# A change to a kernel

A Trainium2 kernel in Tile for eight cores. Each change is traced through the code before it is run; then its result is given, and at the end why.

## The inputs

From the reference program:

~~~python
D_MODEL = 1024
BATCH = 1
SEQ = 1024
DEPTH = 1
N_MIXERS = 3
CHUNK = 64
Q_BLOCK = 128
RMS_EPS = 1e-6
LN_EPS = 1e-5
CONV_WIDTH = D_MODEL
CONV_K = 31
FOX_HEAD_DIM = 64
FOX_HEADS = D_MODEL // FOX_HEAD_DIM
FOX_WIDTH = FOX_HEADS * FOX_HEAD_DIM
SSM_WIDTH = D_MODEL
SSM_GROUP = 16
SSM_GROUPS = SSM_WIDTH // SSM_GROUP
SSM_STATE = 64
DT_MIN = 1e-3
DT_MAX = 1e-1
N_CONV_LAYERS = len(range(0, DEPTH, N_MIXERS))
N_FOX_LAYERS = len(range(1, DEPTH, N_MIXERS))
N_SSM_LAYERS = len(range(2, DEPTH, N_MIXERS))
kernel_name = "interleaved_conv_fox_s5_trunk"
~~~

The reference program's inputs, by name, type and shape, before any split over the cores:

~~~text
x: bfloat16 [1, 1024, 1024]
norm_g: bfloat16 [1, 1024]
a_w_in: bfloat16 [1, 1024, 3072]
a_conv_w: bfloat16 [1, 31, 1024]
a_conv_b: bfloat16 [1, 1024]
a_ln_g: bfloat16 [1, 1024]
a_ln_b: bfloat16 [1, 1024]
a_w_out: bfloat16 [1, 1024, 1024]
b_w_in: bfloat16 [0, 1024, 4112]
b_f_bias: bfloat16 [0, 16]
b_q_norm: bfloat16 [0, 64]
b_k_norm: bfloat16 [0, 64]
b_w_out: bfloat16 [0, 1024, 1024]
c_w_in: bfloat16 [0, 1024, 2048]
c_log_dt: bfloat16 [0, 64]
c_a_re: bfloat16 [0, 64, 64]
c_a_im: bfloat16 [0, 64, 64]
c_b_re: bfloat16 [0, 64, 64, 16]
c_b_im: bfloat16 [0, 64, 64, 16]
c_c_re: bfloat16 [0, 64, 16, 64]
c_c_im: bfloat16 [0, 64, 16, 64]
c_d: bfloat16 [0, 1024]
c_w_glu: bfloat16 [0, 1024, 1024]
c_b_glu: bfloat16 [0, 1024]
c_w_out: bfloat16 [0, 1024, 1024]
~~~

## The kernel

This version passes the check below.

~~~python
from contextlib import ExitStack
import numpy as np
import ml_dtypes
import concourse.bass as bass
from concourse import mybir
from concourse.masks import make_identity
from concourse.libnrt import PhysicalAddress, logical_to_physical_core_id, get_dma_mask_from_physical
BF = mybir.dt.bfloat16
F32 = mybir.dt.float32
ACTF = mybir.ActivationFunctionType
ALU = mybir.AluOpType
ET = mybir.EngineType
SYNC_CLASS = mybir.DependencyClass.Sync
SYNC_REASON = mybir.DependencyReason.DATA
GROUP = [list(range(8))]
AXES = ("core_a", "core_b", "hbm")
D = 1024
KT = 8
TAPS = 31
PIECES = ((0,), (1,), (2,), (3,), (4,), (5,), (6,), (7,))
ND = 5
NT = 4 * TAPS
DEPTH = 6
QUARTERS = (0, 2, 1, 3)
PARTS = (64, 32, 32)
RMS_EPS = 1e-6
LN_EPS = 1e-5
def input_shard_spec():
    return {
        "a_conv_w": (None, None, AXES),
        "a_conv_b": (None, AXES),
    }
def const_table():
    sel = np.zeros((128, 2, 8 * ND), np.float32)
    for g in range(4):
        for tap in range(TAPS):
            for half in range(2):
                j = 30 - tap + g + 4 * half
                if j < 8 * ND:
                    sel[g * TAPS + tap, half, j] = 1.0
    chan = np.zeros((128, 16), np.float32)
    chan[np.arange(128), np.arange(128) % 16] = 1.0
    grp = np.zeros((128, 4), np.float32)
    for g in range(4):
        grp[g * TAPS:(g + 1) * TAPS, g] = 1.0
    rep = np.zeros((128, 128), np.float32)
    for g in range(4):
        rep[np.arange(TAPS), g * TAPS + np.arange(TAPS)] = 1.0
    pad = np.zeros((128, 256 - 148 - 16 * ND), np.float32)
    return np.concatenate([sel.reshape(128, -1), chan, grp, rep, pad], axis=1).astype(ml_dtypes.bfloat16)
def peers(arm):
    node = arm.node_id_4
    me = arm.logical % 8
    base = arm.logical - me
    src = logical_to_physical_core_id(arm.logical, node)
    res = []
    for r in range(8):
        d = logical_to_physical_core_id(base + r, node)
        res.append((PhysicalAddress.from_phys(d, node_id=node), get_dma_mask_from_physical(src, d)))
    return me, res
def near_far(res):
    near = [r for r in range(1, 8) if res[r][1] == 0xffff]
    return near, [r for r in range(1, 8) if r not in near]
def runs(ranks):
    spans = []
    for r in ranks:
        if spans and spans[-1][1] == r:
            spans[-1][1] = r + 1
        else:
            spans.append([r, r + 1])
    return spans
def kernel(tc, ins, outs):
    nc = tc.nc
    out = outs[0][0].rearrange("(s h) k -> s h k", h=8)
    x = ins["x"][0].rearrange("(s h) k -> h s k", h=8)
    w_in = ins["a_w_in"][0].rearrange("(kt k) n -> k kt n", k=128)
    w_out2 = ins["a_w_out"][0].rearrange("(b p h) n -> h p b n", p=128, h=2)
    w_out4 = ins["a_w_out"][0].rearrange("(b p h) n -> h p b n", p=128, h=4)
    PSUM = bass.MemoryType.PSUM
    ctab = nc.inline_tensor(const_table(), name="ctab")
    V, S, P, T = nc.vector, nc.scalar, nc.gpsimd, nc.tensor
    sync = nc.sync
    with ExitStack() as stack:
        p = stack.enter_context(tc.tile_pool(name="s", bufs=1))
        ps = stack.enter_context(tc.tile_pool(name="ps", bufs=1, space=PSUM))
        stack.enter_context(tc.manual_schedule(engines={ET.PE, ET.Activation, ET.DVE, ET.SP, ET.Pool}))
        def bank(i, name, shape, dt=F32):
            return ps.tile(shape, dt, tag=f"b{i}", name=name)
        def sb(name, shape, dt=BF):
            return p.tile(shape, dt, name=name)
        xo = sb("xo", [128, D])
        wab = [sb(f"wab{i}", [128, n, 2, 128]) for i, n in enumerate((4, 2, 2))]
        ws = [sb(f"ws{kt}", [128, 4, 2, 32]) for kt in range(KT)]
        wg = [sb(f"wg{i}", [128, D]) for i in range(KT)]
        wo = sb("wo", [128, 8, D])
        ct = sb("ct", [128, 256])
        par = sb("par", [8, 128])
        cw = sb("cw", [128, 128])
        grow = sb("grow", [128, D + 128])
        gall = sb("gall", [128, D + 128])
        cbias = gall[:, 0:128]
        lng = gall[:, 128:]
        lnb = sb("lnb", [128, D])
        row0 = sb("row0", [128, 128])
        V.memset(cw[:], 0.0)
        V.memset(lnb[:], 0.0)
        identf = sb("identf", [128, 128], F32)
        make_identity(nc, identf[:])
        ident = sb("ident", [128, 128])
        V.tensor_copy(ident[:], identf[:])
        ident = ident[:]
        V.memset(grow[:], 0.0)
        V.memset(row0[:], 0.0)
        V.memset(row0[0:1, :], 1.0)
        for arm in tc.SwitchCoreId([ET.SP], n=128):
            me = arm.logical % 8
            for i in range(2):
                sync.dma_start(out=xo[:, 512 * i:512 * i + 512], in_=x[me, :, 512 * i:512 * i + 512])
            for i, (k0, k1) in enumerate(((0, 4), (4, 6), (6, 8))):
                for a in range(2):
                    if (i, a) == (0, 1):
                        sync.dma_start(out=par[:], in_=ins["norm_g"][0].rearrange("(r c) -> r c", r=8))
                    sync.dma_start(out=wab[i][:, :, a, :], in_=w_in[:, k0:k1, a * D + me * 128:a * D + me * 128 + 128])
                if i == 0:
                    sync.dma_start(out=lnb[0:1, :], in_=ins["a_ln_b"][0:1, :])
                    sync.dma_start(out=ct[:], in_=ctab[:, :])
            rows = grow[:].rearrange("(q p) n -> q p n", p=32)[:, 0]
            sync.dma_start(out=rows[:, 0:128], in_=ins["a_conv_b"][0:1, :].broadcast_to([4, 128]))
            sync.dma_start(out=rows[:, 128:], in_=ins["a_ln_g"][0:1, :].broadcast_to([4, D]))
        S.preload_act_table_set("sigmoid_and_others")
        sel = ct[:, 0:16 * ND].rearrange("p (h j) -> p h j", h=2)
        chan = ct[:, 16 * ND:16 + 16 * ND]
        rep = ct[:, 20 + 16 * ND:148 + 16 * ND]
        hn = [sb(f"hn{i}", [128, 8, len(q), 128]) for i, q in enumerate(PIECES)]
        rall = sb("rall", [128, 8, 1], F32)
        recv = [sb(f"recv{i}", [128, 8, n]) for i, n in enumerate(PARTS)]
        G = sb("G", [128, 8, D])
        cc = stack.enter_context(tc.collective(replica_groups=GROUP, shared_outs=[t[:] for t in hn + recv + [rall, G]], sems=20))
        P.dma_start(out=cw[0:TAPS, :], in_=ins["a_conv_w"][0])
        mhalf = sb("mhalf", [128, 1], F32)
        V.memset(mhalf[:], -0.5)
        uT = [sb(f"uT{o}", [128, 2, 132]) for o in range(4)]
        for o in range(4):
            V.memset(uT[o][:, :, 0:4], 0.0)
        bd = sb("bd", [128, KT, 12, 16])
        V.memset(bd[:, :, 0:4, :], 0.0)
        V.memset(bd[:, :, 8:12, :], 0.0)
        def cols_of(ap, m):
            if m < 4:
                return ap.rearrange("k (b p h) -> k h b p", p=128, h=2)[:, 0, m]
            return ap.rearrange("k (b p h) -> k h b p", p=128, h=4)[:, 1 if m < 6 else 3, m % 2]
        warm = bank(7, "warm", [128, 1, 128])
        def warm_up(n, dst=warm):
            for _ in range(n):
                T.matmul(dst[:, 0, :], lhsT=ident, rhs=ident, start=True, stop=True)
        warm_up(13)
        hnp = [sb(f"hno{i}", [128, n, 128]) for i, n in enumerate((1, 1, 2, 2, 2))]
        hno = [hnp[0][:, 0], hnp[1][:, 0]] + [hnp[kt // 2 + 1][:, kt % 2] for kt in range(2, 8)]
        xT = [bank(t, f"xT{i}", [128, n, 128], BF) for i, (t, n) in enumerate(((0, 1), (1, 1), (2, 2), (3, 2), (5, 2)))]
        for kt in range(KT):
            T.transpose(xT[kt if kt < 2 else kt // 2 + 1][:, 0 if kt < 2 else kt % 2, :], xo[:, kt * 128:(kt + 1) * 128], ident)
            if kt == 3:
                warm_up(1)
        for i in range(5):
            (V.tensor_copy if i % 2 else S.copy)(hnp[i][:], xT[i][:])
        def all_gather(i):
            inc = cc.remote_dma_broadcast_einops(
                hn[i][:].rearrange("k r t s -> k r (t s)"), hno[i],
                remote_sem=cc.sems[i], repeat="R P F -> S P R F")
            cc.wait_inc(cc.sems[i], inc, acquire=[hn[i][:]])
        for i in range(5):
            all_gather(i)
        parT = bank(6, "parT", [128, 8], BF)
        T.transpose(parT[:], par[:], ident[0:8, 0:8])
        prm = sb("prm", [128, 8], F32)
        V.tensor_copy(prm[:], parT[:])
        nt = [bank(4 + i, f"nt{i}", [128, 2, 128]) for i in range(2)]
        def ln_bias(ms):
            for m in ms:
                i = T.matmul(nt[m // 2][:, m % 2, :], lhsT=cols_of(lnb[:], m), rhs=row0[:], start=(m % 2 == 0), stop=False, skip_group_check=True)
            return i
        warm_up(6)
        ln_bias(range(4))
        ss = sb("ss", [128, 2], F32)
        sq = sb("sq", [128, D])
        def scale_w(kt):
            src = wab[max(kt // 2 - 1, 0)][:, kt if kt < 4 else kt % 2].rearrange("k a (j o) -> k o a j", o=4)
            if kt in (0, 3):
                V.tensor_scalar(out=ws[kt][:], in0=src, scalar1=prm[:, kt:kt + 1], scalar2=None, op0=ALU.mult)
            else:
                S.activation(out=ws[kt][:], in_=src, func=ACTF.Copy, scale=prm[:, kt:kt + 1])
        z = [bank(i, f"z{i}", [128, 8, 64]) for i in range(4)]
        def in_proj(i, os=range(4), phs=range(8)):
            for t, kt in enumerate(PIECES[i]):
                for o in os:
                    for ph in phs:
                        T.matmul(z[o][:, ph], lhsT=hn[i][:, ph, t, :], rhs=ws[kt][:, o].rearrange("k a j -> k (a j)"),
                                 start=(kt == 0 and ph == 0), stop=(kt == 7), skip_group_check=True)
        cwp = bank(6, "cwp", [128, 128])
        cw4 = sb("cw4", [128, 128])
        for kt in range(4):
            scale_w(kt)
        V.scalar_tensor_tensor(out=sq[:, 512:], in0=xo[:, 512:], scalar=1.0 / D, in1=xo[:, 512:], op0=ALU.mult, op1=ALU.mult,
                               accum_out=ss[:, 1:2])
        in_proj(0, range(1))
        T.matmul(cwp[:], lhsT=rep, rhs=cw[:], start=True, stop=True)
        in_proj(0, range(1, 4))
        S.copy(cw4[0:NT, :], cwp[0:NT, :])
        grp = sb("grp", [128, 4], F32)
        V.tensor_copy(grp[:], ct[:, 16 + 16 * ND:20 + 16 * ND])
        for g in range(4):
            V.tensor_scalar(out=bd[0:NT, :, 4 + g, :].rearrange("p (o b) c -> p o b c", b=2),
                            in0=cw4[0:NT, :].rearrange("p (c b o) -> p o b c", b=2, o=4),
                            scalar1=grp[0:NT, g:g + 1], scalar2=None, op0=ALU.mult)
        S.activation(out=sq[:, 0:512], in_=xo[:, 0:512], func=ACTF.Square, scale=D ** -0.5, accum_out=ss[:, 0:1])
        rs = sb("rs", [128, 1], F32)
        V.tensor_scalar(out=rs[:], in0=ss[:, 0:1], scalar1=ss[:, 1:2], scalar2=RMS_EPS, op0=ALU.add, op1=ALU.add)
        rr = sb("rr", [128, 1], F32)
        P.tensor_tensor(out=rr[:], in0=rs[:], in1=mhalf[:], op=ALU.pow)
        inc = cc.remote_dma_broadcast_einops(rall[:].rearrange("p r o -> p r o"), rr[:], remote_sem=cc.sems[8], repeat="R P F -> S P R F")
        cc.wait_inc(cc.sems[8], inc, acquire=[rall[:]])
        rb = sb("rb", [128, 1])
        V.tensor_copy(rb[:], rr[:])
        for i in range(5, 8):
            all_gather(i)
        in_proj(1)
        tps = bank(6, "tps", [128, KT, 8 * ND])
        for b in range(KT):
            for half in range(2):
                T.matmul(tps[:, b, :], lhsT=bd[0:NT, b, 4 - 4 * half:12 - 4 * half].rearrange("p g c -> p (g c)"),
                         rhs=sel[0:NT, half, :], start=(b + half == 0), stop=(half == 1), skip_group_check=True)
        toep = sb("toep", [128, KT * ND, 8])
        V.tensor_copy(toep[:].rearrange("p a b -> p (a b)"), tps[:].rearrange("p a b -> p (a b)"))
        hg = sb("hg", [128, KT, 128])
        def scale_own(kt):
            S.activation(out=hg[:, kt, :], in_=hno[kt], func=ACTF.Copy, scale=prm[:, kt:kt + 1])
        for kt in range(5):
            scale_own(kt)
        scale_w(4)
        scale_w(5)
        in_proj(2)
        rqp = bank(7, "rqp", [128, 128])
        T.matmul(rqp[:], lhsT=rb[:].broadcast_to([128, 128]), rhs=ident, start=True, stop=True)
        rqb = sb("rqb", [128, 128])
        S.copy(rqb[:], rqp[:])
        scale_w(6)
        scale_w(7)
        for kt in range(5, 8):
            scale_own(kt)
        for i in range(3, 5):
            in_proj(i)
        W = [sb(f"W{o}", [128, 2 * ND, 16, 8]) for o in range(4)]
        gx = [sb(f"gx{i}", [128, 2, 128]) for i in range(4)]
        def build(eng, o, i0=0, i1=2 * ND):
            eng.tensor_tensor(out=W[o][:, i0:i1], in0=toep[:, 10 * o + i0:10 * o + i1, None, :].broadcast_to([128, i1 - i0, 16, 8]),
                              in1=chan[:, None, :, None].broadcast_to([128, i1 - i0, 16, 8]), op=ALU.mult)
        def gate_rows(i):
            V.tensor_tensor(out=gx[i][:], in0=hg[:, 2 * i:2 * i + 2, :], in1=rqb[:, None, :].broadcast_to([128, 2, 128]), op=ALU.mult)
        build(V, 0, 0, ND)
        for t in [wg[i // 2][:, 512 * (i % 2):512 * (i % 2) + 1] for i in range(DEPTH)]:
            V.tensor_copy(t, W[0][:, 0, 0, 0:1])
        build(V, 0, ND)
        for o in QUARTERS[1:]:
            build(P, o)
        for i in range(2):
            gate_rows(i)
        V.stream_shuffle(gall[:].bitcast(F32), grow[:].bitcast(F32), [0] * 32)
        for i in range(2, 4):
            gate_rows(i)
        chain = []
        def load(**kw):
            i = sync.dma_start(**kw)
            if len(chain) >= DEPTH:
                tc.add_manual_dep(i.ins, chain[-DEPTH].ins.name, mybir.DependencyInfo(SYNC_CLASS, SYNC_REASON), reason="few loads in flight")
            chain.append(i)
        def load_gate(i, h):
            load(out=wg[i][:, 512 * h:512 * h + 512], in_=w_in[:, i, 2 * D + 512 * h:2 * D + 512 * h + 512])
        for i in range(2 * KT - 1):
            load_gate(i // 2, i % 2)
        zr = [sb(f"zr{o}", [128, 8, 64]) for o in range(4)]
        th = [sb(f"th{o}", [128, 8, 32]) for o in range(4)]
        u = [sb(f"u{o}", [128, 8, 32]) for o in range(4)]
        send = [sb(f"send{i}", [128, 8, n]) for i, n in enumerate(PARTS)]
        sgT = [sb(f"sgT{i}", [128, 2, 128]) for i in range(4)]
        st = sb("st", [128, 3, 6], F32)
        mv = sb("mv", [128, 2], F32)
        y = [sb(f"y{n}", [128, 256]) for n in range(4)]
        def send_cols(i):
            inc = cc.remote_dma_broadcast_einops(recv[i][:], send[i][:], remote_sem=cc.sems[9 + i], rearrange="R P S F -> S P R F")
            cc.wait_inc(cc.sems[9 + i], inc, acquire=[recv[i][:]])
        zg = {0: bank(6, "zg0", [128, 2, 128]), 2: bank(7, "zg2", [128, 2, 128])}
        first = (0, 4, 6)
        def gate(kt, ms):
            for m in ms:
                T.matmul(zg7[:] if m == 7 else zg[m // 2][:, m % 2, :], lhsT=cols_of(wg[kt][:], m), rhs=gx[kt // 2][:, kt % 2],
                         start=(kt == 0 and (m % 2 == 0 or m == 7)), stop=(kt == KT - 1), skip_group_check=True)
        def gate_silu(i):
            S.activation(out=sgT[i][:], in_=zg[i][:], func=ACTF.Silu)
        def z_scale(o):
            V.tensor_tensor(out=zr[o][:], in0=z[o][:], in1=rall[:].broadcast_to([128, 8, 64]), op=ALU.mult)
        def sigmoid(o):
            S.activation(out=th[o][:], in_=zr[o][:, :, 32:], func=ACTF.Sigmoid)
        def glu(o):
            V.tensor_tensor(out=u[o][:], in0=th[o][:], in1=zr[o][:, :, 0:32], op=ALU.mult)
        cvp = [None] * 4
        def u_transpose(o):
            cvp[o] = bank(o, f"cv{o}", [128, 4, 128])
            pt = cvp[o][:, 2:4]
            for b in range(2):
                T.matmul(pt[:, b, :], lhsT=u[o][:].rearrange("p h (c b) -> p (h c) b", b=2)[:, :, b], rhs=ident,
                         start=(b == 0), stop=True, skip_group_check=True)
        def u_copy(o):
            S.copy(uT[o][:, :, 4:], cvp[o][:, 2:4])
        cv = [None] * 4
        def conv(o, bs=range(2)):
            cv[o] = cvp[o][:, 0:2].rearrange("p b (c h) -> p b c h", h=8)
            for b in bs:
                for d in range(ND):
                    h = 6 if d == ND - 1 else 8
                    i = T.matmul(cv[o][:, b, :, 0:h], lhsT=uT[o][:, b, 4 - d:132 - d], rhs=W[o][:, b * ND + d, :, 0:h],
                                 start=(b == 0 and d == 0), stop=(d == ND - 1), skip_group_check=True)
            return i
        def conv_out(o):
            if o % 2 == 0:
                dst = send[0][:].rearrange("p h (c b t) -> p t h c b", b=2, t=2)[:, o // 2]
            else:
                dst = send[1 + o // 2][:].rearrange("p h (c b) -> p h c b", b=2)
            return V.tensor_tensor(out=dst, in0=cv[o].rearrange("p b c h -> p h c b"),
                            in1=cbias.rearrange("p (c b o) -> p o c b", b=2, o=4)[:, o, None].broadcast_to([128, 8, 16, 2]), op=ALU.add)
        a, b, c, d = QUARTERS
        def last_pieces(o, ks=(5, 6, 7)):
            for i in ks:
                in_proj(i, [o])
        last_pieces(a, (5, 6))
        last_pieces(b, (5,))
        in_proj(6, [b], range(6))
        last_pieces(a, (7,))
        z_scale(a)
        sigmoid(a)
        in_proj(6, [b], range(6, 8))
        last_pieces(b, (7,))
        z_scale(b)
        sigmoid(b)
        glu(a)
        last_pieces(c)
        z_scale(c)
        glu(b)
        last_pieces(d)
        z_scale(d)
        u_transpose(a)
        u_copy(a)
        sigmoid(c)
        gate(0, (0, 1, 4, 5))
        gate(1, (0, 1, 4))
        u_transpose(b)
        u_copy(b)
        sigmoid(d)
        conv(a)
        glu(c)
        gate(2, (0,))
        u_transpose(c)
        u_copy(c)
        glu(d)
        conv_out(a)
        behind = conv(b)
        conv_out(b)
        send_cols(0)
        u_transpose(d)
        u_copy(d)
        conv(c)
        conv_out(c)
        send_cols(1)
        mark = conv(d)
        conv_out(d)
        send_cols(2)
        S.preload_act_table_set("silu_and_others")
        nt += [bank(2, "nt2", [128, 2, 128]), bank(1, "nt3", [128, 2, 128])]
        ln_bias(range(4, 8))
        chain[-DEPTH] = behind
        load_gate(KT - 1, 1)
        chain[-DEPTH] = mark
        late = []
        for n in range(4):
            cols = slice(n * 256, (n + 1) * 256)
            for m, src in ((0, w_out2[0, :, 0:2]), (2, w_out2[0, :, 2:4]), (4, w_out4[1]), (6, w_out4[3])):
                kw = dict(out=wo[:, m:m + 2, cols], in_=src[:, :, cols])
                if n == 3 and m > 0:
                    late.append(kw)
                else:
                    load(**kw)
        zg[1] = bank(0, "zg1", [128, 2, 128])
        zg[3] = bank(3, "zg3", [128, 2, 128])
        zg7 = None
        gate(2, (1,))
        for kt in range(3, KT):
            gate(kt, (0, 1))
        gate_silu(0)
        zg7 = bank(6, "zg7", [128, 128])
        for kt in range(KT - 1):
            gate(kt, (2, 3))
        gate(1, (5,))
        for kt in range(2, 5):
            gate(kt, (4, 5))
        gate(KT - 1, (2, 3))
        gate_silu(1)
        for kt in range(5, KT):
            gate(kt, (4, 5))
        gate_silu(2)
        for kt in range(4):
            gate(kt, (6,))
        for i in range(3):
            V.bn_stats(st[:, i, :], recv[i][:].rearrange("p r c -> p (r c)"))
            if i == 1:
                V.tensor_scalar(out=st[:, 0, 2:3], in0=st[:, 0, 2:3], scalar1=D * LN_EPS, scalar2=None, op0=ALU.add)
        V.bn_aggr(mv[:], st[:].rearrange("p a b -> p (a b)"))
        lr = sb("lr", [128, 1], F32)
        P.tensor_tensor(out=lr[:], in0=mv[:, 1:2], in1=mhalf[:], op=ALU.pow)
        for t in [hno[7][0:1, 0:1]] + [t[0:1, 0, 0:1] for t in send]:
            P.memset(t, 0.0)
        xg = [sb(f"xg{i}", [128, 8 * n]) for i, n in enumerate(PARTS)]
        dl = sb("dl", [128, 128])
        sv = [sb(f"sv{i}", [128, 2, 128]) for i in range(4)]
        vT = [sb(f"vT{i}", [128, 2, 128]) for i in range(4)]
        yp = [[bank(0, "yp0a", [128, 128]), bank(7, "yp0b", [128, 128])]] + [[bank(b, f"yp{n}", [128, 256])] for n, b in ((1, 4), (2, 5), (3, 2))]
        gains = [lng.rearrange("p (i h) -> p h i", h=h)[:, o] for h, o in ((2, 0), (4, 1), (4, 3))]
        def out_proj(n, ms):
            w = 256 // len(yp[n])
            for m in ms:
                for i, t in enumerate(yp[n]):
                    c = slice(n * 256 + i * w, n * 256 + i * w + w)
                    if m >= 0:
                        mm = T.matmul(t[:], lhsT=vT[m // 2][:, m % 2, :], rhs=wo[:, m, c], start=(m == 0 and i == 0), stop=(m == 7))
                    elif i > 0:
                        T.matmul(t[:], lhsT=ident, rhs=xo[:, c], start=True, stop=False)
            return mm
        for i in range(3):
            rows = recv[i][:].rearrange("p r c -> p (r c)")
            V.scalar_tensor_tensor(out=xg[i][:], in0=rows, scalar=mv[:, 0:1], in1=gains[i], op0=ALU.subtract, op1=ALU.mult)
            if i == 0:
                V.tensor_scalar(out=dl[:], in0=ident, scalar1=lr[:], scalar2=None, op0=ALU.mult)
            for b in range(PARTS[i] // 16):
                m = first[i] + b
                T.matmul(nt[m // 2][:, m % 2, :], lhsT=xg[i][:, 128 * b:128 * b + 128], rhs=dl[:], start=False, stop=True, skip_group_check=True)
            for kt in ((4, 5, 6, 7), (0, 1), range(2, 8))[i]:
                gate(kt, (6,) if i == 0 else (7,))
        def silu_mul(j):
            S.activation(out=sv[j][:], in_=nt[j][:], func=ACTF.Silu)
            if j < 3:
                V.tensor_tensor(out=vT[j][:], in0=sv[j][:], in1=sgT[j][:], op=ALU.mult)
            else:
                for i, t in enumerate((zg[3][:, 0], zg7[:])):
                    S.activation(out=sgT[j][:, i], in_=t, func=ACTF.Silu)
                    V.tensor_tensor(out=vT[j][:, i], in0=sv[j][:, i], in1=sgT[j][:, i], op=ALU.mult)
        for j in range(4):
            silu_mul(j)
        for n in range(4):
            if n == 0:
                release = out_proj(0, range(-1, 6))
                out_proj(0, range(6, 8))
            else:
                out_proj(n, range(8))
            for i, t in enumerate(yp[n]):
                w = 256 // len(yp[n])
                dst = y[n][:, i * w:i * w + w]
                e = S.copy(dst, t[:]) if i else V.tensor_tensor(out=dst, in0=t[:], in1=xo[:, n * 256:n * 256 + w], op=ALU.add)
            if n == 0:
                for arm in tc.SwitchCoreId([ET.SP], n=128):
                    for kw, before in zip(late, chain[-DEPTH:]):
                        i = sync.dma_start(**kw)
                        after = before if arm.logical % 8 == 0 else release
                        tc.add_manual_dep(i.ins, after.ins.name, mybir.DependencyInfo(SYNC_CLASS, SYNC_REASON), reason="few loads in flight, then after the first quarter")
        for arm in tc.SwitchCoreId([ET.Pool], n=128):
            me, res = peers(arm)
            dst, mask = res[0]
            near, far = near_far(res)
            for n in range(4):
                if me != 0:
                    cc.remote_dma(G[:, me, n * 256:(n + 1) * 256], y[n][:], remote_sem=cc.sems[(12 if mask == 0xffff else 16) + n],
                                  pid=dst.pnc, routing_id=dst.rid, dma_engine_mask=mask)
                else:
                    for grp_, sem in ((near, 12), (far, 16)):
                        cc.wait_inc(cc.sems[sem + n], sum(bin(res[r][1]).count("1") for r in grp_),
                                    acquire=[G[:, r, n * 256:(n + 1) * 256] for r in grp_])
        for arm in tc.SwitchCoreId([ET.SP, ET.Activation], n=128):
            me, res = peers(arm)
            if me == 0:
                near, far = near_far(res)
                for n in range(2):
                    S.dma_start(out=out[:, 0, n * 256:(n + 1) * 256], in_=y[n][:])
                for kind, n in ((1, 0), (2, 0), (1, 1), (2, 1), (1, 2), (2, 2), (1, 3), (2, 3)):
                    cols = slice(n * 256, (n + 1) * 256)
                    if kind == 1 and n > 1:
                        sync.dma_start(out=out[:, 0, cols], in_=y[n][:])
                    for a, b in runs(near if kind == 1 else far):
                        sync.dma_start(out=out[:, a:b, cols], in_=G[:, a:b, cols])
~~~

## The check

Each version is built for the chip and then run in the instruction-level simulator with its race detector on. The run must end, and the outputs must be finite and agree with the reference within bounds. A version can fail by a data race, a semaphore race, a deadlock, NaN or inf, wrong values, a read of memory that it has not written, or a refusal by the build. The simulator fills memory that was never written with NaN and refuses most reads of bytes that still belong to an earlier tile. Tile gives a tile its slot at its first write; tiles of one tag take their slots in the order in which the code first writes them, while other ready work may be reordered; a deadlock over slots is found when the kernel is built.

## Change 1, to the kernel above

~~~diff
--- before.py
+++ after.py
@@ -142,9 +142,10 @@
         uT = [sb(f"uT{o}", [128, 2, 132]) for o in range(4)]
         for o in range(4):
             V.memset(uT[o][:, :, 0:4], 0.0)
-        bd = sb("bd", [128, KT, 12, 16])
-        V.memset(bd[:, :, 0:4, :], 0.0)
-        V.memset(bd[:, :, 8:12, :], 0.0)
+        bd = sb("bd", [128, KT, 2, 4, 16])
+        toep = sb("toep", [128, KT * ND, 8])
+        taps = toep[:].rearrange("p (k d) h -> p k (d h)", d=ND)
+        V.memset(taps[64:, :, 0:4], 0.0)
         def cols_of(ap, m):
             if m < 4:
                 return ap.rearrange("k (b p h) -> k h b p", p=128, h=2)[:, 0, m]
@@ -175,12 +176,16 @@
         prm = sb("prm", [128, 8], F32)
         V.tensor_copy(prm[:], parT[:])
         nt = [bank(4 + i, f"nt{i}", [128, 2, 128]) for i in range(2)]
-        def ln_bias(ms):
-            for m in ms:
-                i = T.matmul(nt[m // 2][:, m % 2, :], lhsT=cols_of(lnb[:], m), rhs=row0[:], start=(m % 2 == 0), stop=False, skip_group_check=True)
-            return i
         warm_up(6)
-        ln_bias(range(4))
+        for t in nt:
+            for b in range(2):
+                T.matmul(t[:, b], lhsT=ident, rhs=ident, start=(b == 0), stop=True, skip_group_check=True)
+        bcp = bank(6, "bcp", [128, KT])
+        for m in range(KT):
+            T.matmul(bcp[:, m:m + 1], lhsT=cols_of(lnb[:], m), rhs=row0[:, 0:1], start=(m == 0), stop=True, skip_group_check=True)
+        bcol = sb("bcol", [128, KT], F32)
+        def ln_bias(i):
+            S.copy(nt[i][:], bcol[:, 2 * i:2 * i + 2, None].broadcast_to([128, 2, 128]))
         ss = sb("ss", [128, 2], F32)
         sq = sb("sq", [128, D])
         def scale_w(kt):
@@ -200,6 +205,7 @@
         cw4 = sb("cw4", [128, 128])
         for kt in range(4):
             scale_w(kt)
+        V.tensor_copy(bcol[:], bcp[:])
         V.scalar_tensor_tensor(out=sq[:, 512:], in0=xo[:, 512:], scalar=1.0 / D, in1=xo[:, 512:], op0=ALU.mult, op1=ALU.mult,
                                accum_out=ss[:, 1:2])
         in_proj(0, range(1))
@@ -209,12 +215,13 @@
         grp = sb("grp", [128, 4], F32)
         V.tensor_copy(grp[:], ct[:, 16 + 16 * ND:20 + 16 * ND])
         for g in range(4):
-            V.tensor_scalar(out=bd[0:NT, :, 4 + g, :].rearrange("p (o b) c -> p o b c", b=2),
+            V.tensor_scalar(out=bd[0:NT, :, 0, g, :].rearrange("p (o b) c -> p o b c", b=2),
                             in0=cw4[0:NT, :].rearrange("p (c b o) -> p o b c", b=2, o=4),
                             scalar1=grp[0:NT, g:g + 1], scalar2=None, op0=ALU.mult)
         S.activation(out=sq[:, 0:512], in_=xo[:, 0:512], func=ACTF.Square, scale=D ** -0.5, accum_out=ss[:, 0:1])
         rs = sb("rs", [128, 1], F32)
         V.tensor_scalar(out=rs[:], in0=ss[:, 0:1], scalar1=ss[:, 1:2], scalar2=RMS_EPS, op0=ALU.add, op1=ALU.add)
+        V.tensor_copy(bd[0:NT, :, 1], bd[0:NT, :, 0])
         rr = sb("rr", [128, 1], F32)
         P.tensor_tensor(out=rr[:], in0=rs[:], in1=mhalf[:], op=ALU.pow)
         inc = cc.remote_dma_broadcast_einops(rall[:].rearrange("p r o -> p r o"), rr[:], remote_sem=cc.sems[8], repeat="R P F -> S P R F")
@@ -226,15 +233,15 @@
         in_proj(1)
         tps = bank(6, "tps", [128, KT, 8 * ND])
         for b in range(KT):
-            for half in range(2):
-                T.matmul(tps[:, b, :], lhsT=bd[0:NT, b, 4 - 4 * half:12 - 4 * half].rearrange("p g c -> p (g c)"),
-                         rhs=sel[0:NT, half, :], start=(b + half == 0), stop=(half == 1), skip_group_check=True)
-        toep = sb("toep", [128, KT * ND, 8])
-        V.tensor_copy(toep[:].rearrange("p a b -> p (a b)"), tps[:].rearrange("p a b -> p (a b)"))
+            T.matmul(tps[:, b, :], lhsT=bd[0:NT, b].rearrange("p r g c -> p (r g c)"),
+                     rhs=sel[0:NT, 0, :], start=(b == 0), stop=True, skip_group_check=True)
+        V.tensor_copy(taps[0:64], tps[0:64])
         hg = sb("hg", [128, KT, 128])
         def scale_own(kt):
             S.activation(out=hg[:, kt, :], in_=hno[kt], func=ACTF.Copy, scale=prm[:, kt:kt + 1])
         for kt in range(5):
+            if kt == 3:
+                S.copy(taps[64:, :, 4:], tps[64:, :, 0:8 * ND - 4])
             scale_own(kt)
         scale_w(4)
         scale_w(5)
@@ -247,6 +254,8 @@
         scale_w(7)
         for kt in range(5, 8):
             scale_own(kt)
+        for i in range(2):
+            ln_bias(i)
         for i in range(3, 5):
             in_proj(i)
         W = [sb(f"W{o}", [128, 2 * ND, 16, 8]) for o in range(4)]
@@ -333,16 +342,17 @@
                 in_proj(i, [o])
         last_pieces(a, (5, 6))
         last_pieces(b, (5,))
-        in_proj(6, [b], range(6))
+        last_pieces(b, (6,))
+        in_proj(5, [c], range(3))
         last_pieces(a, (7,))
         z_scale(a)
         sigmoid(a)
-        in_proj(6, [b], range(6, 8))
         last_pieces(b, (7,))
         z_scale(b)
         sigmoid(b)
         glu(a)
-        last_pieces(c)
+        in_proj(5, [c], range(3, 8))
+        last_pieces(c, (6, 7))
         z_scale(c)
         glu(b)
         last_pieces(d)
@@ -351,7 +361,8 @@
         u_copy(a)
         sigmoid(c)
         gate(0, (0, 1, 4, 5))
-        gate(1, (0, 1, 4))
+        gate(1, (0, 1, 4, 5))
+        gate(2, (1,))
         u_transpose(b)
         u_copy(b)
         sigmoid(d)
@@ -375,7 +386,8 @@
         send_cols(2)
         S.preload_act_table_set("silu_and_others")
         nt += [bank(2, "nt2", [128, 2, 128]), bank(1, "nt3", [128, 2, 128])]
-        ln_bias(range(4, 8))
+        ln_bias(2)
+        ln_bias(3)
         chain[-DEPTH] = behind
         load_gate(KT - 1, 1)
         chain[-DEPTH] = mark
@@ -391,14 +403,12 @@
         zg[1] = bank(0, "zg1", [128, 2, 128])
         zg[3] = bank(3, "zg3", [128, 2, 128])
         zg7 = None
-        gate(2, (1,))
         for kt in range(3, KT):
             gate(kt, (0, 1))
         gate_silu(0)
         zg7 = bank(6, "zg7", [128, 128])
         for kt in range(KT - 1):
             gate(kt, (2, 3))
-        gate(1, (5,))
         for kt in range(2, 5):
             gate(kt, (4, 5))
         gate(KT - 1, (2, 3))
@@ -406,8 +416,11 @@
         for kt in range(5, KT):
             gate(kt, (4, 5))
         gate_silu(2)
-        for kt in range(4):
+        for kt in range(KT):
             gate(kt, (6,))
+        S.activation(out=sgT[3][:, 0], in_=zg[3][:, 0], func=ACTF.Silu)
+        for kt in range(2):
+            gate(kt, (7,))
         for i in range(3):
             V.bn_stats(st[:, i, :], recv[i][:].rearrange("p r c -> p (r c)"))
             if i == 1:
@@ -438,21 +451,19 @@
             V.scalar_tensor_tensor(out=xg[i][:], in0=rows, scalar=mv[:, 0:1], in1=gains[i], op0=ALU.subtract, op1=ALU.mult)
             if i == 0:
                 V.tensor_scalar(out=dl[:], in0=ident, scalar1=lr[:], scalar2=None, op0=ALU.mult)
+            if i == 2:
+                for kt in (6, 7):
+                    gate(kt, (7,))
             for b in range(PARTS[i] // 16):
                 m = first[i] + b
                 T.matmul(nt[m // 2][:, m % 2, :], lhsT=xg[i][:, 128 * b:128 * b + 128], rhs=dl[:], start=False, stop=True, skip_group_check=True)
-            for kt in ((4, 5, 6, 7), (0, 1), range(2, 8))[i]:
-                gate(kt, (6,) if i == 0 else (7,))
-        def silu_mul(j):
+            for kt in ((2, 3), (4, 5), ())[i]:
+                gate(kt, (7,))
+        for j in range(4):
+            if j == 3:
+                S.activation(out=sgT[3][:, 1], in_=zg7[:], func=ACTF.Silu)
             S.activation(out=sv[j][:], in_=nt[j][:], func=ACTF.Silu)
-            if j < 3:
-                V.tensor_tensor(out=vT[j][:], in0=sv[j][:], in1=sgT[j][:], op=ALU.mult)
-            else:
-                for i, t in enumerate((zg[3][:, 0], zg7[:])):
-                    S.activation(out=sgT[j][:, i], in_=t, func=ACTF.Silu)
-                    V.tensor_tensor(out=vT[j][:, i], in0=sv[j][:, i], in1=sgT[j][:, i], op=ALU.mult)
-        for j in range(4):
-            silu_mul(j)
+            V.tensor_tensor(out=vT[j][:], in0=sv[j][:], in1=sgT[j][:], op=ALU.mult)
         for n in range(4):
             if n == 0:
                 release = out_proj(0, range(-1, 6))
~~~

### Trace

1. Hunks in order.
 - `bd` becomes `[128, KT, 2, 4, 16]`, its two zero memsets go, `toep` moves up with a view `taps`, and `taps[64:, :, 0:4]` is zeroed.
 - The `ln_bias` matmuls for `nt[0]`, `nt[1]` (banks 4, 5) become identity matmuls. New `bcp` (tag `b6`) and `bcol` appear, and `ln_bias(i)` becomes an `S.copy` into `nt[i]`.
 - `bcol` is filled by `V.tensor_copy`.
 - `bd` is written at repeat 0, then copied to repeat 1.
 - `tps` takes one matmul per `b`. `toep` is filled by DVE (rows 0-63) and ACT (rows 64-127).
 - `ln_bias(0)`, `ln_bias(1)` are called after `scale_own`.
 - `in_proj` pieces 5 and 6 of quarters b and c are reordered.
 - Gate matmuls for m = 0, 1, 5 move, then those for m = 6, 7.
 - `ln_bias(2)`, `ln_bias(3)` follow the `nt +=` line.
 - The silu tail is rewritten around `sgT[3]`.

2. Does the new Toeplitz table hold the old values? In `const_table`, `j = 30 - tap + g + 4 * half`; for half 0 it spans 0 to 33, for half 1 it spans 4 to 37, both under 40. Formerly rows 64-127 came from half 1, so upper[j] = lower[j-4], with zeros at j = 0..3. Now `lhsT=bd[0:NT, b].rearrange("p r g c -> p (r g c)")` has 2*4*16 = 128 columns, and both halves use `sel[0:NT, 0, :]`. `S.copy(taps[64:, :, 4:], tps[64:, :, 0:8 * ND - 4])` moves 36 columns, 0..35, to 4..39. The dropped columns 36..39 are zero. The values agree.

3. Is every byte of `toep` written? The view `p (k d) h -> p k (d h)` gives `[128, 8, 40]` with a contiguous run of 40. Rows 0-63 are copied whole; rows 64-127 get 0:4 from the memset and 4:40 from ACT. `bd` rows 0..123 are written at repeat 0 for g = 0..3, then `V.tensor_copy(bd[0:NT, :, 1], bd[0:NT, :, 0])` fills repeat 1; rows 124-127 are not read. No NaN source remains here.

4. Is `tps` accumulated properly? It is 8*40*4 = 1280 bytes in bank 6. `start=(b == 0)` clears the bits of the bank on all four quadrants (M = 128). Trips b = 1, 4 and 7 meet clear bits on their own columns and overwrite. DVE reads partitions 0-63 and ACT reads 64-127: the quadrants are disjoint, which the Trainium skill's PSUM page reports as clean. The next tile of `b6`, `zg0`, waits for both readers.

5. Tag `b6` order: `parT`, then `bcp`, `cwp`, `tps`, `zg0`, `zg7`. Could `bcp` close a cycle? `bcp` needs DVE's `prm` copy, which depends only on the earlier transpose. `cwp` needs `V.tensor_copy(bcol[:], bcp[:])`, which stands behind `scale_w(0)` and `scale_w(3)`; those need `wab[0]` and `prm` only. PE meets `in_proj(0, range(1))` before `cwp`, and it needs `ws[0]` and the gathered piece. Every edge points backwards in the program.

6. Does `bcol` hold the right bias? For m, `lhsT=cols_of(lnb[:], m)` is `[128, 128]` and `row0[:, 0:1]` is 1 in row 0 and 0 elsewhere, while `lnb` is zero outside row 0. So `bcp[p, m]` is the bias of column p of block m. Start is at m = 0 only; later columns overwrite. `bcol[:, 2 * i:2 * i + 2, None]` broadcast to `[128, 2, 128]` puts m = 2i + b at `nt[i][:, b]`, as before. ACT writes fp32 into PSUM, which is legal.

7. The suspicious part: is an ACT-written seed added to, or overwritten, by `start=False`? The PSUM page says that ScalarE writes neither set nor clear `has_written`, and that a later matmul without `first_mm` adds only where the bit is set. For banks 4 and 5, `T.matmul(t[:, b], lhsT=ident, rhs=ident, start=(b == 0), ...)` sets columns 0-127 and 128-255 on all quadrants. The next tiles of those tags, `yp1` and `yp2`, come after the `nt` readers. No other `start=True` touches the two banks between, so the bits hold.

8. Banks 2 and 1 get no identity matmul for `nt2`, `nt3`. What do the bits there say? Bank 2 last held `cv2`, bank 1 `cv1`. `u_transpose` sets columns 256-511. Then `conv` starts with `start=(b == 0 and d == 0)`, which clears the bank. At b = 0, d = 0 it writes `cv[o][:, 0, :, 0:8]`, 16*8 = 128 columns; b = 1, d = 0 writes the next 128; d = 4 with h = 6 covers a subset. `lhsT=uT[o][:, b, 4 - d:132 - d]` has 128 columns, so all quadrants are written. Columns 0-255 are thus set, exactly the extent of `nt2`/`nt3` at the start of the bank. The seed is added to.

9. Is the ACT seed ordered against its neighbours? `nt2` takes the slot only after `conv_out(2)` has read `cv2`, and `nt3` after `conv_out(1)`. Both are DVE instructions earlier in the program, and neither waits on a later ACT instruction. The accumulating matmul then depends on the ACT write through the tile. `Copy` is filler in every table set, so the silu preload does not spoil it.

10. Are `in_proj` pieces complete? Quarter b gets 5, 6, 7. Quarter c gets piece 5 as phases 0-2 then 3-7, then 6 and 7. `start` needs `kt == 0`, so the order only shifts sums. Each `z_scale` still follows piece 7 of its own quarter.

11. Gate counts.
 - m = 0: kt 0, 1, 2, then 3..7. m = 1: the same, with kt 2 through the moved `gate(2, (1,))`.
 - m = 4, 5: kt 0, 1, then 2..4, then 5..7.
 - m = 2, 3: 0..6, then 7.
 - m = 6: 0..7 in one loop.
 - m = 7: 0, 1, then (2, 3), (4, 5), and (6, 7) ahead of the i = 2 matmuls.

 Each is met once, and the starting trip is first in its bank. The earlier `gate(1, (5,))` needs load 3 and `gate(2, (1,))` load 4; these wait only on earlier loads and the DVE touches of `wg`, while the load tied to `behind` fills the second half of `wg[7]`. No cycle forms.

12. Tail: `sgT[3][:, 0]` is read from `zg[3][:, 0]` after all eight m = 6 trips. Nothing writes bank 3 later, since m = 7 goes to `zg7`. `zg7` exists before its first trip and follows `gate_silu(0)`, which frees bank 6. At j = 3 the second half is read after kt = 6, 7. `vT[3]` then has both halves of both operands.

13. Weighing: no step leaves an open fault. The riskiest access is the `start=False` matmul on the seeded `nt2`/`nt3`; it is closed by the `conv` line whose d = 0 trips set columns 0-255 of the same banks. The forecast is a pass, the residual doubt being how the simulator carries written-bits across a tile change.

Verdict before the run: it passes the check (chance of passing: 88 in 100).

### Result

The version passed the check.

## Why change 1 passed

A near version deadlocked:

~~~text
concourse.bass_interp.DeadlockException: Deadlock detected!
Tile cwp_1918 (needed by I-1933, InstMatmult from kernel.py::208) is waiting for a slot of tag 'b6' of pool 'ps' (bufs=1); all of that tag's slots are held by bcp_1902.
If the tiles on a line above must be live at the same time, raise bufs= for their tag or give some of them another tag.
Core 0, ins I-1934, InstMatmult from kernel.py::199 deadlocked waiting for instruction I-1933, InstMatmult from kernel.py::208 to start in instruction I-1934
Core 0, ins I-1935, InstMatmult from kernel.py::199 deadlocked waiting for instruction I-1934, InstMatmult from kernel.py::199 to start in instruction I-1935
[cut]
~~~

From that version to this one:

~~~diff
--- before.py
+++ after.py
@@ -177,5 +177,8 @@
         V.tensor_copy(prm[:], parT[:])
         nt = [bank(4 + i, f"nt{i}", [128, 2, 128]) for i in range(2)]
-        warm_up(10)
+        warm_up(6)
+        for t in nt:
+            for b in range(2):
+                T.matmul(t[:, b], lhsT=ident, rhs=ident, start=(b == 0), stop=True, skip_group_check=True)
         bcp = bank(6, "bcp", [128, KT])
         for m in range(KT):
@@ -203,4 +206,5 @@
         for kt in range(4):
             scale_w(kt)
+        V.tensor_copy(bcol[:], bcp[:])
         V.scalar_tensor_tensor(out=sq[:, 512:], in0=xo[:, 512:], scalar=1.0 / D, in1=xo[:, 512:], op0=ALU.mult, op1=ALU.mult,
                                accum_out=ss[:, 1:2])
@@ -215,5 +219,4 @@
                             in0=cw4[0:NT, :].rearrange("p (c b o) -> p o b c", b=2, o=4),
                             scalar1=grp[0:NT, g:g + 1], scalar2=None, op0=ALU.mult)
-        V.tensor_copy(bcol[:], bcp[:])
         S.activation(out=sq[:, 0:512], in_=xo[:, 0:512], func=ACTF.Square, scale=D ** -0.5, accum_out=ss[:, 0:1])
         rs = sb("rs", [128, 1], F32)
~~~

The easiest break is the `b6` slot, with `bufs=1`. `cwp` cannot take it until `bcp`'s last reader is done, and that reader is `V.tensor_copy(bcol[:], bcp[:])` on DVE. Under `tc.manual_schedule` each engine keeps its written order.

In this version that copy stands right after the `scale_w` loop. Ahead of it on DVE are `scale_w(0)` and `scale_w(3)`, which need only `wab[0]` and `prm`; nothing there needs `cwp`.

In the near version the copy stood after the `bd` loop. Those `tensor_scalar` instructions read `cw4`, which `S.copy` fills from `cwp`. So `cwp` waited for `bcp`'s slot, the slot for the copy, the copy for the `bd` writes ahead of it, and those for `cwp`. The message names the slot part: `cwp_1918`, needed by I-1933, with `b6` "held by bcp_1902"; I-1934 and I-1935 queue behind it on PE. The DVE part follows from the code, since the message is cut.

The rule comes from message and code: under `tc.manual_schedule`, which keeps the written order of each engine listed in `engines=` (here all five), a one-slot tag's last reader on a listed engine must not stand behind work that needs the next tile. The ACT seeds hold as well: identity matmuls set the bits in banks 4 and 5, and `conv` sets columns 0 to 255 in banks 2 and 1.

The trace in hindsight. The forecast was right. Step 5 decided it: it walked the `b6` order and found the `bcol` copy behind only `scale_w(0)` and `scale_w(3)`, which is the edge that the near version turned round. Steps 7 and 8 closed the other risk, seeds under `start=False`.

Step 1 is false in one place: "Gate matmuls for m = 0, 1, 5 move". Only m = 1 at kt 2 and m = 5 at kt 1 move there; `gate(2, (0,))` and the m = 0 entries stay. Step 11's counts are unaffected.

The pass agrees with step 13's forecast that the simulator's written-bits carry across the tile change in banks 1 and 2. Each `nt` column block gets one accumulating matmul onto its seed, so a lost bit would drop only the bias; the pass therefore settles the doubt only if `a_ln_b` is not near zero, and its values are not printed. That a chip does the same rests on the PSUM page; not run.

To carry over. When a change puts a new tile into a one-slot PSUM tag between existing tiles, walk its last reader's engine queue backwards and check that nothing ahead of that reader needs the next tile of the tag.
